# A change to a kernel

A Trainium2 kernel in raw Bass. Each change is traced through the code before it is run; then its result is given, and at the end why.

## The inputs

From the reference program:

~~~python
D_MODEL = 2048
BATCH = 1
SEQ = 256
DEPTH = 1
CHUNK = 64
HEAD_DIM = 128
EPS = 1e-6
A_HEADS = D_MODEL // HEAD_DIM
A_LEFT_CHUNKS = 8
A_BAND = (A_LEFT_CHUNKS + 1) * CHUNK
A_MAX_REL = 128
A_WIDTH = A_HEADS * HEAD_DIM
B_HEADS = D_MODEL // (2 * HEAD_DIM)
B_QK_WIDTH = B_HEADS * 2 * HEAD_DIM
B_V_WIDTH = B_HEADS * 2 * HEAD_DIM
Q_BLOCK = 128
C_WIDTH = D_MODEL
C_GROUPS = 16
CONV_K = 3
N_BRANCH = 3
D_FF = 4 * D_MODEL
IN_COLS = 3 * A_WIDTH + 2 * B_QK_WIDTH + B_V_WIDTH + 3 * C_WIDTH
kernel_name = "chunk_causal_hybrid_gated_trunk"
_drawn_inputs = setup_inputs
def setup_inputs(seed: int = 0) -> dict:
    key = jax.random.key(seed)
    ks = jax.random.split(key, 24)
    f32 = jnp.float32
    def nrm(k, shape, scale):
        return jax.random.normal(k, shape, f32) * scale
    D = D_MODEL
    return {
        "x": nrm(ks[0], (BATCH, SEQ, D), 1.0),
        "norm1_g": 1.0 + nrm(ks[1], (DEPTH, D), 0.02),
        "w_in": nrm(ks[2], (DEPTH, D, IN_COLS), D ** -0.5),
        "w_gate": nrm(ks[3], (DEPTH, D, N_BRANCH * D), D ** -0.5),
        "b_gate": nrm(ks[4], (DEPTH, N_BRANCH * D), 0.01),
        "a_qn_g": 1.0 + nrm(ks[5], (DEPTH, HEAD_DIM), 0.02),
        "a_kn_g": 1.0 + nrm(ks[6], (DEPTH, HEAD_DIM), 0.02),
        "a_rel_bias": nrm(ks[7], (DEPTH, A_HEADS, 2 * A_MAX_REL + 1), 0.1),
        "b_qn_g": 1.0 + nrm(ks[8], (DEPTH, HEAD_DIM), 0.02),
        "b_kn_g": 1.0 + nrm(ks[9], (DEPTH, HEAD_DIM), 0.02),
        "b_lq1": nrm(ks[10], (DEPTH, HEAD_DIM), 0.1),
        "b_lk1": nrm(ks[11], (DEPTH, HEAD_DIM), 0.1),
        "b_lq2": nrm(ks[12], (DEPTH, HEAD_DIM), 0.1),
        "b_lk2": nrm(ks[13], (DEPTH, HEAD_DIM), 0.1),
        "b_subln_g": 1.0 + nrm(ks[14], (DEPTH, 2 * HEAD_DIM), 0.02),
        "c_conv_w": nrm(ks[15], (DEPTH, CONV_K, C_WIDTH), CONV_K ** -0.5),
        "w_o": nrm(ks[16], (DEPTH, D, D), D ** -0.5),
        "norm2_g": 1.0 + nrm(ks[17], (DEPTH, D), 0.02),
        "w_mlp1": nrm(ks[18], (DEPTH, D, D_FF), D ** -0.5),
        "w_mlp2": nrm(ks[19], (DEPTH, D_FF, D), D_FF ** -0.5),
    }
def setup_inputs(seed=0):
    import zlib
    import numpy as np
    out = dict(_drawn_inputs(seed))
    spreads = {}
    factors = {'b_gate': 8.0,
     'a_qn_g': 8.0,
     'a_kn_g': 8.0,
     'a_rel_bias': 8.0,
     'b_qn_g': 6.439,
     'b_kn_g': 6.013,
     'b_subln_g': 7.569,
     'norm2_g': 3.45}
    for name, (base, spread) in spreads.items():
        noise = np.random.default_rng([zlib.crc32(name.encode()), seed]).standard_normal(out[name].shape)
        drawn = base * np.exp(spread * noise) if base else spread * noise
        out[name] = __import__('jax').numpy.asarray(drawn.astype(out[name].dtype))
    for name, factor in factors.items():
        out[name] = (out[name] * factor).astype(out[name].dtype)
    return out
~~~

## The kernel

This version passes the check below. Parts that the changes do not touch are left out, as marked.

~~~python
import math
from contextlib import ExitStack
import concourse.bass as bass
from concourse import mybir
def build_trunk(nc, x, norm1_g, w_in, w_gate, b_gate, a_qn_g, a_kn_g, a_rel_bias, b_qn_g, b_kn_g,
                b_lq1, b_lk1, b_lq2, b_lk2, b_subln_g, c_conv_w, w_o, norm2_g, w_mlp1, w_mlp2, out):
    F32, F32R = mybir.dt.float32, mybir.dt.float32r
    ALU, ACT, AX = mybir.AluOpType, mybir.ActivationFunctionType, mybir.AxisListType
    MUL, ADD, SUB = ALU.mult, ALU.add, ALU.subtract
    P = 128
    D = x.shape[2]
    NB = x.shape[1] // P
    T = NB * P
    N = 512
    KT = D // P
    STEPS = KT // 2
    HD = 128
    GROUPS = D // N
    NC = 12
    MAPS = N // HD
    KT4 = N // P
# ... lines 22 to 24 left out
    EXT = 384
# ... lines 26 to 29 left out
    RAW, RING = 4, 4
    AHEAD = RING - 1
    QUARTERS = w_mlp1.shape[2] // D
    WO0 = GROUPS * NC
    MLP0 = WO0 + GROUPS
    MC = 2 * GROUPS
    K_A, Q_A, V_A, G_A, K_B, Q_B, V_B, G_B, C_G, X_C, B_G, G_C = range(NC)
    PARTS = {K_A: (w_in, D), Q_A: (w_in, 0), V_A: (w_in, 2 * D), G_A: (w_gate, 0),
             K_B: (w_in, 4 * D), Q_B: (w_in, 3 * D), V_B: (w_in, 5 * D), G_B: (w_gate, D),
             C_G: (w_in, 7 * D), X_C: (w_in, 8 * D), B_G: (w_in, 6 * D), G_C: (w_gate, 2 * D)}
    def by_ktile(w):
        return w[0].rearrange("(k p) n -> p k n", p=P)
    ctx = ExitStack()
    with ctx:
        def sb(name, shape, dt=F32):
            return ctx.enter_context(nc.sbuf_tensor(name, shape, dt))
        def sem(name):
            return ctx.enter_context(nc.semaphore(name))
        act_in = sb("act_in", [P, 2, KT, T], F32R)
        act_mid = sb("act_mid", [P, 2, KT, T], F32R)
        raw = sb("raw", [P, RAW, 4, N])
        w_hi = sb("w_hi", [P, RING, 2, N], F32R)
        w_lo = sb("w_lo", [P, RING, 2, N], F32R)
        resid = sb("resid", [P, NB, D])
        kbuf = sb("kbuf", [P, NB, N])
        qbuf = sb("qbuf", [P, NB, N])
        vbuf = sb("vbuf", [P, NB, N])
# ... lines 57 to 63 stand in the diff
        conv_w = sb("conv_w", [P, 3, N])
        gate_b = sb("gate_b", [P, 3, N])
# ... lines 66 to 72 stand in the diff
        lam_v = vbuf[:, 0, :].rearrange("p (v d) -> p v d", v=4)
        lam2 = sb("lam2", [P, 2])
        lam_e = sb("lam_e", [P, 2])
        neg_lam = sb("neg_lam", [P, 1])
        ss_x = sb("ss_x", [P, NB, 4])
        ss_h = sb("ss_h", [P, NB, 4])
# ... lines 79 to 94 left out
        rel_ext = nc.dram_tensor("rel_ext", (D // HD, EXT), F32, kind="Internal")
        acc = [ctx.enter_context(nc.psum_tensor(f"acc{p}", [P, NB, N], F32)) for p in range(2)]
        side = [ctx.enter_context(nc.psum_tensor(f"side{p}", [P, 2 * N], F32)) for p in range(2)]
        s3 = sbuf_s[:, :].rearrange("p (m k) -> p m k", m=MAPS)
        scratch = sbuf_s[:, 0:NB * N]
        scratch2 = scratch.rearrange("p (b n) -> p b n", b=NB)
# ... lines 101 to 107 stand in the diff
        step_done = sem("step_done")
        acc_read = [sem(f"acc_read{p}") for p in range(2)]
# ... lines 110 to 116 stand in the diff
        rel_stored = sem("rel_stored")
        rel_loaded = sem("rel_loaded")
# ... lines 119 to 131 stand in the diff
        rx_done = sem("rx_done")
        kq_gain_done = sem("kq_gain_done")
# ... lines 134 to 143 left out
        k_hi = sem("k_hi")
        q_hi = sem("q_hi")
# ... lines 146 to 160 left out
        taps_done = sem("taps_done")
        tap_sum = sem("tap_sum")
# ... lines 163 to 169 stand in the diff
        rh_done = sem("rh_done")
        hid_squared = sem("hid_squared")
# ... lines 172 to 174 left out
        SIDE = [["kT_a", "scores_a", "pT_a", "kT_b", "scores_b", "pT_b", "mixT"],
                ["qT_a", "scores_a", "pT_a", "out_a", "qT_b", "scores_b", "out_b"]]
        FIRST_SIDE = GROUPS // 2
        def side_no(p, g, name):
            return g * len(SIDE[p]) + (FIRST_SIDE + SIDE[p].index(name) + 1)
        H2_SIDE = FIRST_SIDE + GROUPS * len(SIDE[0])
# ... lines 181 to 183 left out
        def read_no(chunk):
            return chunk // 2 + 1
# ... lines 186 to 189 left out
        def _(sp):
            def column(g, col=0):
                return g * N + col if isinstance(g, int) else (g + 1) * N + (col - N)
            def load_weights(w, chunk, n0):
                for q in range(RAW):
                    sp.wait_ge(lo_ready, (chunk - 1) * STEPS + 2 * q + 2)
                    sp.dma_start(raw[:, q, :, :], by_ktile(w)[:, 4 * q:4 * q + 4, bass.ds(n0, N)]) \
                        .then_inc(raw_full[q], 16)
            def load_down(w, chunk, f, n):
                wk = w[0].rearrange("(k p) n -> p k n", p=P)
                for q in range(RAW):
                    sp.wait_ge(lo_ready, (chunk - 1) * STEPS + 2 * q + 2)
                    sp.dma_start(raw[:, q, :, :], wk[:, bass.ds(f * KT + 4 * q, 4), n * N:(n + 1) * N]) \
                        .then_inc(raw_full[q], 16)
            def load_group_constants(g):
                first = isinstance(g, int) and g == 0
                if first:
                    sp.wait_ge(rel_stored, 16)
                else:
                    sp.wait_ge(side_read[1], side_no(1, g - 1, "scores_a"))
# ... lines 210 to 212 left out
                if not first:
                    sp.wait_ge(conv_done, g + 1)
                taps = c_conv_w[0, :, bass.ds(column(g), N)]
                sp.dma_start(conv_w[:, :, :], taps.partition_broadcast(P)).then_inc(taps_in, 16)
                if not first:
                    sp.wait_ge(gate_done, g * 3)
                bias = b_gate[0, :].rearrange("(j n) -> j n", j=3)[:, bass.ds(column(g), N)]
                sp.dma_start(gate_b[:, :, :], bias.partition_broadcast(P)).then_inc(gateb_in, 16)
            def group_chunks(g, chunks):
                for c in chunks:
                    if c == 1 and not (isinstance(g, int) and g == 0):
                        load_group_constants(g)
                    w, col = PARTS[c]
                    load_weights(w, chunk_of(g, c), column(g, col))
            xr = x[0].rearrange("(b p) d -> p b d", p=P)
            w, col = PARTS[0]
# ... lines 229 to 237 stand in the diff
                group_chunks(i, range(2, NC))
                group_chunks(i + 1, range(2))
# ... lines 240 to 248 stand in the diff
                for n in range(GROUPS):
                    load_down(w_mlp2, f * MC + (MLP0 + GROUPS + n), f, n)
            with sp.Fori(0, QUARTERS) as f:
                quarter(f)
            outr = out[0].rearrange("(b p) d -> p b d", p=P)
            for n in range(GROUPS):
                last = MLP0 + QUARTERS * MC - GROUPS + n
                sp.wait_ge(acc_read[last % 2], read_no(last))
                sp.dma_start(outr[:, :, n * N:(n + 1) * N], resid[:, :, n * N:(n + 1) * N]) \
                    .then_inc(stored, 16)
            sp.wait_ge(stored, 16 * GROUPS)
        @block.tensor
        def _(pe):
            def product(o, left, right, start=True, stop=True):
                nc.tensor.matmul(o, left[0], right[0], start=start, stop=False)
                nc.tensor.matmul(o, left[0], right[1], start=False, stop=False)
                return nc.tensor.matmul(o, left[1], right[0], start=False, stop=stop)
            def transpose_tile(pair, src):
                for t in range(KT4):
                    for b in range(NB):
                        last = nc.tensor.transpose(side[pair][:, t * T + b * P:t * T + (b + 1) * P],
                                                   src[:, b, t * P:(t + 1) * P], ident[:, :])
                return last
            def step(chunk, parity, s, act):
                pe.wait_ge(lo_ready, chunk * STEPS + (s + 1))
# ... lines 274 to 281 left out
            def free_acc(g, per, c):
                pe.wait_ge(acc_read[c % 2], acc_no(g, per, c) - 1)
            def start_side(pair, no):
                pe.wait_ge(side_read[pair], no - 1)
            def transpose_keys(g, c):
                no = side_no(0, g, "kT_a" if c == K_A else "kT_b")
# ... lines 288 to 293 left out
                last.then_inc(side_full[0], 1)
            def transpose_queries(g, c):
                no = side_no(1, g, "qT_a" if c == Q_A else "qT_b")
                start_side(1, no)
                pe.wait_ge(acc_read[c % 2], acc_no(g, NC, c))
                for m in range(MAPS):
                    for b in range(NB):
                        last = nc.tensor.transpose(side[1][:, m * T + b * P:m * T + (b + 1) * P],
                                                   qbuf[:, b, m * HD:(m + 1) * HD], ident[:, :])
                last.then_inc(side_full[1], 1)
            def scores(g, br):
# ... lines 305 to 316 stand in the diff
                pe.wait_ge(exp_done, g * 2 + 1)
                for t in list(range(8, 12)) + list(range(8)):
                    m, part = t // 3, t % 3
                    o = side[t // 8][:, (t % 8) * P:(t % 8 + 1) * P]
                    last = nc.tensor.transpose(o, s3[:, m, part * P:(part + 1) * P], ident[:, :])
                    if t == 11:
                        last.then_inc(side_full[1], 1)
                last.then_inc(side_full[0], 1)
            def transpose_probs_b(g):
                start_side(0, side_no(0, g, "pT_b"))
                pe.wait_ge(comb_done, g + 1)
                for t in range(6):
                    m, part = 2 * (t // 3), t % 3
                    last = nc.tensor.transpose(side[0][:, t * P:(t + 1) * P],
                                               s3[:, m, part * P:(part + 1) * P], ident[:, :])
                last.then_inc(side_full[0], 1)
            def values(g, br, heads, width):
                start_side(1, side_no(1, g, "out_" + br))
                pe.wait_ge(side_read[0], side_no(0, g, "pT_" + br))
                c = V_A if br == "a" else V_B
                pe.wait_ge(acc_read[c % 2], acc_no(g, NC, c))
                for h in range(heads):
                    cols = slice(h * width, (h + 1) * width)
# ... lines 340 to 345 left out
                last.then_inc(side_full[1], 1)
            def transpose_mix(g):
                start_side(0, side_no(0, g, "mixT"))
                pe.wait_ge(mix_done, g + 1)
                transpose_tile(0, mix).then_inc(side_full[0], 1)
            def group_chunks(g, chunks):
                first = isinstance(g, int) and g == 0
                for c in chunks:
                    for s in range(STEPS):
                        if s == 0 and not (first and c < 2):
                            free_acc(g, NC, c)
                        if (c, s) == (0, 5) and not first:
                            transpose_mix(g - 1)
                        elif (c, s) == (1, 5):
                            transpose_keys(g, K_A)
                        elif (c, s) == (2, 2):
                            transpose_queries(g, Q_A)
                        elif (c, s) == (3, 0):
                            scores(g, "a")
                        elif (c, s) == (4, 1):
                            transpose_probs_a(g)
                        elif (c, s) == (4, 5):
                            values(g, "a", MAPS, HD)
                        elif (c, s) == (5, 5):
                            transpose_keys(g, K_B)
                        elif (c, s) == (6, 2):
                            transpose_queries(g, Q_B)
                        elif (c, s) == (7, 0):
                            scores(g, "b")
                        elif (c, s) == (8, 1):
                            transpose_probs_b(g)
                        elif (c, s) == (8, 4):
                            values(g, "b", MAPS // 2, 2 * HD)
                        if first and c == 0:
                            if s % 2 == 0:
                                pe.wait_ge(side_read[s // 2 % 2], s // 4 + 1)
                            if s == 1:
                                transpose_x(1)
                            elif s == 2:
                                transpose_x(2)
                            elif s == 4:
                                transpose_x(3)
                        step(chunk_of(g, c), c % 2, s, act_in)
# ... lines 389 to 407 stand in the diff
                        free_acc(0, 2, WO0 + n)
                        if n == 0:
                            pe.wait_ge(side_read[0], side_no(0, GROUPS - 2, "mixT"))
                    if (n, s) == (0, 5):
                        transpose_mix(GROUPS - 1)
                    if (n, s) == (0, 6):
                        pe.wait_ge(side_read[0], side_no(0, GROUPS - 1, "mixT"))
# ... lines 415 to 417 left out
            def transpose_hidden(f, j):
                start_side(0, f * GROUPS + (HID_SIDE + j + 1))
                pe.wait_ge(acc_read[j % 2], f * (MC // 2) + read_no(MLP0 + j))
                transpose_tile(0, qbuf).then_inc(side_full[0], 1)
            def quarter_chunks(f, chunks):
                first = isinstance(f, int) and f == 0
                for j in chunks:
                    for s in range(STEPS):
                        if s == 0:
                            pe.wait_ge(acc_read[j % 2], f * (MC // 2) + (MLP0 + j) // 2)
                        if first and j == 0:
                            if s == 0:
                                pe.wait_ge(side_read[0], H2_SIDE + GROUPS - 1)
                            elif s == 3:
                                transpose_h2(GROUPS - 1)
                            elif s == 6:
                                pe.wait_ge(side_read[0], H2_SIDE + GROUPS)
                        if 1 <= j <= GROUPS and s == 2:
                            transpose_hidden(f, j - 1)
                        if j == GROUPS and s == 0:
                            pe.wait_ge(side_read[0], f * GROUPS + (HID_SIDE + GROUPS - 1))
                        if j == GROUPS and s == 6:
                            pe.wait_ge(side_read[0], f * GROUPS + (HID_SIDE + GROUPS))
# ... lines 441 to 445 left out
            quarter_chunks(QUARTERS - 1, range(1, MC))
        @block.scalar
# ... lines 448 to 454 stand in the diff
                                     ACT.Copy).then_inc(hi_ready, 1)
            def result_of(chunk):
                act.wait_ge(step_done, chunk * STEPS + STEPS)
            def evacuate(g, c, dst):
                result_of(chunk_of(g, c))
                nc.scalar.activation(dst[:, 0, :], acc[c % 2][:, 0, :], ACT.Copy, scale=r_x[:, 0:1])
                nc.scalar.activation(dst[:, 1, :], acc[c % 2][:, 1, :], ACT.Copy, scale=r_x[:, 1:2]) \
                    .then_inc(acc_read[c % 2], 1)
# ... lines 463 to 474 stand in the diff
                cols = slice(0, T) if b == 1 else slice(T, T + P)
                for m in range(MAPS):
                    i = b * MAPS + m
                    last = nc.scalar.activation(s3[:, m, cols], s3[:, m, cols], ACT.Exp,
# ... lines 479 to 481 left out
            def gate(g, c):
                act.wait_ge(acc_read[c % 2], acc_no(g, NC, c))
                nc.scalar.activation(gbuf[:, :, :], gbuf[:, :, :], ACT.Sigmoid).then_inc(gate_done, 1)
            def probs_out(g, br, tiles):
                act.wait_ge(side_full[0], side_no(0, g, "pT_" + br))
                nc.scalar.activation(pT[:, 0:tiles, :],
                                     side[0][:, 0:tiles * P].rearrange("p (t k) -> p t k", k=P),
                                     ACT.Copy).then_inc(side_read[0], 1)
            def square_sums_b(g):
                act.wait_ge(side_full[1], side_no(1, g, "out_b"))
                act.wait_ge(rsum_done, g * 2 + 2)
                for b in range(NB):
                    for h in range(2):
                        i = 2 * b + h
                        m = MAPS * b + 2 * h
                        cols = slice(b * N + h * 2 * HD, b * N + (h + 1) * 2 * HD)
                        last = nc.scalar.activation(scratch[:, cols], side[1][:, cols], ACT.Square,
                                                    scale=r_sum[:, m:m + 1],
                                                    accum_out=ss_b[:, i:i + 1])
                last.then_inc(ssb_done, 1)
            def shift_u(g):
                act.wait_ge(acc_read[X_C % 2], acc_no(g, NC, X_C))
                act.wait_ge(zero_rows, g + 1)
# ... lines 505 to 510 stand in the diff
                                     side[pair][:, :].rearrange("p (t k) -> p t k", t=KT4),
                                     ACT.Copy).then_inc(act_hi, 1)
            def group_chunks(g, chunks):
                first = isinstance(g, int) and g == 0
                for c in chunks:
                    for s in range(STEPS):
# ... lines 517 to 530 stand in the diff
                            if s == 1:
                                gate(g - 1, G_C)
                            elif s == 5:
                                split_high(0, side_no(0, g - 1, "mixT"), act_mid, g - 1)
# ... lines 535 to 550 left out
                        elif (c, s) == (4, 2):
                            act.wait_ge(conv_done, g + 1)
# ... lines 553 to 573 left out
                        elif (c, s) == (9, 0):
                            evacuate(g, C_G, kbuf)
# ... lines 576 to 590 stand in the diff
            group_chunks(0, [0])
            act.wait_ge(lam_sum, 1)
# ... lines 593 to 595 left out
            group_chunks(0, [1])
# ... lines 597 to 600 left out
            def x1_squares(n):
                act.wait_ge(acc_read[n % 2], read_no(WO0 + n))
# ... lines 603 to 608 left out
            for n in range(GROUPS):
                for s in range(STEPS):
                    round_weights(WO0 + n, s + AHEAD)
                    if (n, s) == (0, 1):
                        gate(GROUPS - 1, G_C)
                    elif (n, s) == (0, 5):
                        split_high(0, side_no(0, GROUPS - 1, "mixT"), act_mid, GROUPS - 1)
# ... lines 616 to 622 stand in the diff
                    last = nc.scalar.activation(qbuf[:, b, :], acc[j % 2][:, b, :], ACT.Relu,
                                                scale=r_h[:, b:b + 1])
                last.then_inc(acc_read[j % 2], 1)
            def square_hidden(f, j):
                act.wait_ge(side_full[0], f * GROUPS + (HID_SIDE + j + 1))
                nc.scalar.activation(kbuf[:, :, :], side[0][:, :].rearrange("p (b n) -> p b n", b=NB),
                                     ACT.Square).then_inc(hid_squared, 1)
            def hidden_high(f, j):
                act.wait_ge(hid_squared, f * GROUPS + (j + 1))
                nc.scalar.activation(act_mid[:, 0, j * KT4:(j + 1) * KT4, :],
                                     kbuf[:, :, :].rearrange("p b (t k) -> p (b t) k", k=T),
                                     ACT.Copy).then_inc(act_hi, 1)
            def quarter_chunks(f, chunks, last_quarter=False):
                first = isinstance(f, int) and f == 0
                for j in chunks:
                    for s in range(STEPS):
                        if not (last_quarter and j == MC - 1 and s + AHEAD >= STEPS):
                            round_weights(f * MC + (MLP0 + j), s + AHEAD)
                        if first and j == 0:
# ... lines 642 to 648 stand in the diff
                            elif s == 3:
                                square_hidden(f, j - 1)
# ... lines 651 to 658 left out
        def _(dve):
            def low_weights(chunk, i, reuse=True):
                q, half = i % STEPS // 2, i % 2
                dve.wait_ge(hi_ready, chunk * STEPS + (i + 1))
                if reuse:
                    dve.wait_ge(step_done, chunk * STEPS + (i - RING + 1))
                nc.vector.tensor_tensor(w_lo[:, i % RING, :, :], raw[:, q, 2 * half:2 * half + 2, :],
                                        w_hi[:, i % RING, :, :].bitcast(F32), SUB).then_inc(lo_ready, 1)
            def result_of(chunk):
                dve.wait_ge(step_done, chunk * STEPS + STEPS)
# ... lines 669 to 675 left out
            def keys_low(g, br):
                i = "ab".index(br)
                dve.wait_ge(side_full[0], side_no(0, g, "kT_" + br))
                dve.wait_ge(k_hi, g * 2 + (i + 1))
                nc.vector.scalar_tensor_tensor(
                    out=kT[:, 1, :, :], in0=side[0][:, :].rearrange("p (m t) -> p m t", m=MAPS),
                    scalar=kq_gain[:, i:i + 1], in1=kT[:, 0, :, :].bitcast(F32), op0=MUL, op1=SUB) \
# ... lines 683 to 691 stand in the diff
                    if br == "a":
                        dve.wait_ge(rel_ready, g + 1)
                pair, width = (0, T) if b == 1 else (1, P)
                dve.wait_ge(side_full[pair], side_no(pair, g, "scores_" + br))
                for m in range(MAPS):
# ... lines 697 to 705 left out
                last.then_inc(side_read[pair], 1)
            def row_max(g, br):
                dve.wait_ge(side_read[1], side_no(1, g, "scores_" + br))
# ... lines 709 to 716 left out
            def difference(g):
# ... lines 718 to 720 left out
                nc.vector.scalar_tensor_tensor(out=lam_ratio[:, :], in0=pairs[:, :, 0],
                                               scalar=neg_lam[:, 0:1], in1=rpairs[:, :, 1],
                                               op0=MUL, op1=MUL).then_inc(ratio_done, 1)
                dve.wait_ge(ratio_done, g + 1)
                for b in range(NB):
                    cols = slice(0, T) if b == 1 else slice(T, T + P)
# ... lines 727 to 732 left out
            def gate_sum(g, c, j):
# ... lines 734 to 739 left out
                last.then_inc(acc_read[c % 2], 1)
            def probs_out_a(g):
                dve.wait_ge(side_full[1], side_no(1, g, "pT_a"))
                nc.vector.tensor_copy(pT[:, 8:12, :], side[1][:, 0:N].rearrange("p (t k) -> p t k", k=P)) \
                    .then_inc(side_read[1], 1)
            def out_a(g, b):
                if b == 0:
                    dve.wait_ge(side_full[1], side_no(1, g, "out_a"))
                    dve.wait_ge(gate_done, g * 3 + 1)
                    dve.wait_ge(rsum_done, g * 2 + 1)
                for m in range(MAPS):
                    cols = slice(m * HD, (m + 1) * HD)
# ... lines 752 to 755 left out
                if b == 1:
                    last.then_inc(side_read[1], 1)
# ... lines 758 to 761 left out
            def out_b(g):
                dve.wait_ge(rstdb_done, g + 1)
                first_sums = r_sum[:, :].rearrange("p (i two) -> p i two", two=2)[:, :, 0]
                nc.vector.tensor_tensor(coef_b[:, :], first_sums, r_b[:, :], MUL).then_inc(coefb_done, 1)
                dve.wait_ge(coefb_done, g + 1)
                for b in range(NB):
                    for h in range(2):
                        i = 2 * b + h
                        cols = slice(b * N + h * 2 * HD, b * N + (h + 1) * 2 * HD)
# ... lines 771 to 773 left out
                last.then_inc(side_read[1], 1)
            def times(g, c, dst):
# ... lines 776 to 780 left out
                last.then_inc(acc_read[c % 2], 1)
            def add_c(g):
                dve.wait_ge(gate_done, g * 3 + 3)
                dve.wait_ge(acc_read[B_G % 2], acc_no(g, NC, B_G))
                nc.vector.tensor_tensor(kbuf[:, :, :], kbuf[:, :, :], gbuf[:, :, :], MUL) \
                    .then_inc(gated_c, 1)
                dve.wait_ge(gated_c, g + 1)
# ... lines 788 to 793 stand in the diff
                tiles = bass.ds(n * KT4, KT4)
                nc.vector.tensor_tensor(dst[:, 1, tiles, :],
                                        side[pair][:, :].rearrange("p (t k) -> p t k", t=KT4),
                                        dst[:, 0, tiles, :].bitcast(F32), SUB).then_inc(side_read[pair], 1)
            def group_chunks(g, chunks):
                first = isinstance(g, int) and g == 0
                for c in chunks:
# ... lines 801 to 817 stand in the diff
                                mean_squares_x()
                            elif s == 7:
                                lambda_products()
# ... lines 821 to 849 left out
                        elif (c, s) == (4, 2):
                            dve.wait_ge(conv_done, g + 1)
# ... lines 852 to 879 left out
                        elif (c, s) == (10, 0):
                            dve.wait_ge(acc_read[C_G % 2], acc_no(g, NC, C_G))
                            times(g, X_C, kbuf)
# ... lines 883 to 896 stand in the diff
                dve.wait_ge(ssx_done, 1)
                nc.vector.tensor_scalar(ms_x[:, :], ms_x[:, :], 1.0 / D, EPS, MUL, ADD).then_inc(msx_done, 1)
            def extend_rel_rows():
                dve.wait_ge(rel_in, 16)
                nc.vector.tensor_copy(rel_rows[:, REL:EXT],
                                      rel_rows[:, REL - 1:REL].to_broadcast([D // HD, EXT - REL])) \
                    .then_inc(rel_rows_done, 1)
            def prepare_gains():
                dve.wait_ge(small_in, 16 * 10)
                for i in range(2):
# ... lines 907 to 913 stand in the diff
                for i in range(2):
                    nc.vector.tensor_tensor(lam_v[:, 2 * i, :], lam_v[:, 2 * i, :], lam_v[:, 2 * i + 1, :],
                                            MUL).then_inc(lam_prod, 1)
                dve.wait_ge(lam_prod, 2)
                nc.vector.tensor_reduce(lam2[:, :], lam_v[:, 0:4:2, :], AX.X, ADD).then_inc(lam_sum, 1)
            def negative_lambda():
                dve.wait_ge(lam_exp, 1)
                nc.vector.tensor_tensor(neg_lam[:, :], lam_e[:, 1:2], lam_e[:, 0:1], SUB) \
                    .then_inc(lam_diff, 1)
# ... lines 923 to 933 stand in the diff
            dve.wait_ge(conv_done, 1)
            dve.wait_ge(mask_ready, 1)
            with dve.Fori(0, GROUPS - 1) as i:
                group_chunks(i, range(2, NC))
                group_chunks(i + 1, range(2))
            group_chunks(GROUPS - 1, range(2, NC))
            def add_residual(chunk, parity, n):
                result_of(chunk)
# ... lines 942 to 955 stand in the diff
                    low_weights(WO0 + n, s + AHEAD)
                    if n == 0:
# ... lines 958 to 961 left out
                            add_c(GROUPS - 1)
                        elif s == 5:
# ... lines 964 to 975 stand in the diff
                    for s in range(STEPS):
                        if not (last_quarter and j == MC - 1 and s + AHEAD >= STEPS):
                            low_weights(f * MC + (MLP0 + j), s + AHEAD)
# ... lines 979 to 986 stand in the diff
                                    .then_inc(ssh_done, 1)
                                dve.wait_ge(ssh_done, 1)
# ... lines 989 to 995 stand in the diff
                            dve.wait_ge(act_hi, f * GROUPS + (HI0 + GROUPS + j))
                            tiles = slice((j - 1) * KT4, j * KT4)
                            nc.vector.tensor_tensor(
                                act_mid[:, 1, tiles, :],
                                kbuf[:, :, :].rearrange("p b (t k) -> p (b t) k", k=T),
                                act_mid[:, 0, tiles, :].bitcast(F32), SUB).then_inc(side_read[0], 1)
# ... lines 1002 to 1010 left out
        def _(pool):
            nc.gpsimd.memset(ident[:, :], 0.0).then_inc(ident_set, 1)
# ... lines 1013 to 1018 left out
            nc.gpsimd.memset(mask[0:CHUNK, T - CHUNK:T], NEG).then_inc(mask_ready, 1)
# ... lines 1020 to 1023 left out
            pool.dma_start(rel_rows[:, 0:REL], a_rel_bias[0]).then_inc(rel_in, 16)
# ... lines 1025 to 1027 left out
            for i, v in enumerate((b_lq1, b_lk1, b_lq2, b_lk2)):
                pool.dma_start(lam_v[:, i, :], v[0, :].partition_broadcast(P)).then_inc(small_in, 16)
# ... lines 1030 to 1033 left out
            pool.dma_start(rel_ext.ap(), rel_rows[:, :]).then_inc(rel_stored, 16)
            pool.wait_ge(msx_done, 1)
            rsqrt(r_x[:, :], ms_x[:, :], NB).then_inc(rx_done, 1)
            def square(g, c, src, e):
                pool.wait_ge(acc_read[c % 2], acc_no(g, NC, c))
                nc.gpsimd.tensor_tensor(scratch2, src[:, :, :], src[:, :, :], MUL).then_inc(sq_done, 1)
# ... lines 1040 to 1111 left out
~~~

## The check

Each version is built for the chip and then run in the instruction-level simulator with its race detector on. The run must end, and the outputs must be finite and agree with the reference within bounds. A version can fail by a data race, a semaphore race, a deadlock, NaN or inf, wrong values, a read of memory that it has not written, or a refusal by the build. The simulator fills memory that was never written with NaN and refuses most reads of bytes that still belong to an earlier tile.

## Change 1, to the kernel above

~~~diff
--- before.py
+++ after.py
@@ -57,7 +57,9 @@
         gbuf = sb("gbuf", [P, NB, N])
         mix = sb("mix", [P, NB, N])
         kT = act_mid[:, :, KT - MAPS:KT, :]
-        qT = sb("qT", [P, 2, MAPS, T], F32R)
+        qT = sb("qT", [P, 2, MAPS, P], F32R)
+        kT0 = sb("kT0", [P, MAPS, P])
+        qT0 = sb("qT0", [P, MAPS, P])
         sbuf_s = sb("scores", [P, MAPS * 3 * P])
         pbuf = sb("pbuf", [P, 4 * N])
         rel = sb("rel", [P, MAPS, 2 * P])
@@ -66,7 +68,9 @@
         sub_g = sb("sub_g", [P, 2, 2 * HD])
         mask = sb("mask", [P, 2 * P])
         ident = sb("ident", [P, P])
-        rel_rows = sb("rel_rows", [D // HD, EXT])
+        norm_rows = pbuf[0:2 * KT, 0:P]
+        norm_g = sb("norm_g", [P, 2, KT])
+        rel_rows = gbuf[0:D // HD, 0, 0:EXT]
         gains = sb("gains", [P, 4])
         kq_gain = sb("kq_gain", [P, 2])
         neg_half = sb("neg_half", [P, 8])
@@ -101,7 +105,6 @@
         pT = pbuf[:, 0:12 * P].rearrange("p (t k) -> p t k", t=12)
         u1 = pbuf[:, 0:NB * N].rearrange("p (b n) -> p b n", b=NB)
         u2 = pbuf[:, NB * N:2 * NB * N].rearrange("p (b n) -> p b n", b=NB)
-        scaled = [mix, gbuf]
         raw_full = [sem(f"raw_full{q}") for q in range(RAW)]
         hi_ready = sem("hi_ready")
         lo_ready = sem("lo_ready")
@@ -110,7 +113,11 @@
         side_full = [sem(f"side_full{p}") for p in range(2)]
         side_read = [sem(f"side_read{p}") for p in range(2)]
         act_hi = sem("act_hi")
+        first_raw = sem("first_raw")
         x_in = [sem(f"x_in{n}") for n in range(GROUPS)]
+        norm_in = sem("norm_in")
+        norm_turned = sem("norm_turned")
+        norm_ready = sem("norm_ready")
         small_in = sem("small_in")
         rel_in = sem("rel_in")
         rel_rows_done = sem("rel_rows_done")
@@ -119,13 +126,11 @@
         rel_ready = sem("rel_ready")
         taps_in = sem("taps_in")
         gateb_in = sem("gateb_in")
-        gain2_in = sem("gain2_in")
         ident_set = sem("ident_set")
         ident_ready = sem("ident_ready")
         mask_set = sem("mask_set")
         mask_ready = sem("mask_ready")
         half_ready = sem("half_ready")
-        x_scaled = sem("x_scaled")
         x_squared = sem("x_squared")
         ssx_done = sem("ssx_done")
         msx_done = sem("msx_done")
@@ -163,7 +168,6 @@
         conv_done = sem("conv_done")
         gated_c = sem("gated_c")
         mix_done = sem("mix_done")
-        x1_scaled = sem("x1_scaled")
         x1_squared = sem("x1_squared")
         ssh_done = sem("ssh_done")
         msh_done = sem("msh_done")
@@ -229,9 +233,14 @@
             for n in range(GROUPS):
                 cols = slice(n * N, (n + 1) * N)
                 sp.dma_start(resid[:, :, cols], xr[:, :, cols]).then_inc(x_in[n], 16)
-                sp.dma_start(pbuf[:, cols], norm1_g[0, cols].partition_broadcast(P)).then_inc(x_in[n], 16)
-                sp.dma_start(raw[:, n, :, :], by_ktile(w)[:, 4 * n:4 * n + 4, col:col + N]) \
-                    .then_inc(raw_full[n], 16)
+                if n == 0:
+                    sp.dma_start(raw[:, 0, 0:2, :], by_ktile(w)[:, 0:2, col:col + N]) \
+                        .then_inc(first_raw, 16)
+                    sp.dma_start(raw[:, 0, 2:4, :], by_ktile(w)[:, 2:4, col:col + N]) \
+                        .then_inc(raw_full[0], 16)
+                else:
+                    sp.dma_start(raw[:, n, :, :], by_ktile(w)[:, 4 * n:4 * n + 4, col:col + N]) \
+                        .then_inc(raw_full[n], 16)
             group_chunks(0, [1])
             load_group_constants(0)
             with sp.Fori(0, GROUPS - 1) as i:
@@ -240,9 +249,6 @@
             group_chunks(GROUPS - 1, range(2, NC))
             for n in range(GROUPS):
                 load_weights(w_o, WO0 + n, n * N)
-                if n == 0:
-                    sp.wait_ge(conv_done, GROUPS + 1)
-                    sp.dma_start(pbuf[:, :], norm2_g[0, :].partition_broadcast(P)).then_inc(gain2_in, 16)
             def quarter(f):
                 for j in range(GROUPS):
                     load_weights(w_mlp1, f * MC + (MLP0 + j), f * D + j * N)
@@ -305,12 +311,14 @@
                 name = "scores_" + br
                 pe.wait_ge(side_read[0], side_no(0, g, "kT_" + br))
                 pe.wait_ge(side_read[1], side_no(1, g, "qT_" + br))
-                for pair, queries, width in ((0, slice(P, T), T), (1, slice(0, P), P)):
-                    for m in range(MAPS):
-                        last = product(side[pair][:, m * width:(m + 1) * width],
-                                       [qT[:, part, m, queries] for part in range(2)],
-                                       [kT[:, part, m, 0:width] for part in range(2)])
-                    last.then_inc(side_full[pair], 1)
+                for m in range(MAPS):
+                    last = product(side[0][:, m * T:(m + 1) * T], [qT[:, part, m, :] for part in range(2)],
+                                   [kT[:, part, m, :] for part in range(2)])
+                last.then_inc(side_full[0], 1)
+                for m in range(MAPS):
+                    last = nc.tensor.matmul(side[1][:, m * P:(m + 1) * P], qT0[:, m, :], kT0[:, m, :],
+                                            start=True, stop=True)
+                last.then_inc(side_full[1], 1)
             def transpose_probs_a(g):
                 start_side(1, side_no(1, g, "pT_a"))
                 start_side(0, side_no(0, g, "pT_a"))
@@ -389,19 +397,24 @@
             def transpose_x(n):
                 if n >= 2:
                     start_side(n % 2, n // 2 + 1)
-                pe.wait_ge(x_scaled, n + 1)
-                transpose_tile(n % 2, scaled[n % 2]).then_inc(side_full[n % 2], 1)
+                pe.wait_ge(x_in[n], 16)
+                transpose_tile(n % 2, resid[:, :, n * N:(n + 1) * N]).then_inc(side_full[n % 2], 1)
             pe.wait_ge(ident_ready, 1)
+            pe.wait_ge(norm_in, 32)
+            nc.tensor.transpose(acc[1][:, 0, 0:2 * KT], norm_rows, ident[0:2 * KT, 0:2 * KT]) \
+                .then_inc(norm_turned, 1)
             transpose_x(0)
-            group_chunks(0, range(2))
+            group_chunks(0, [0])
+            pe.wait_ge(norm_ready, 1)
+            group_chunks(0, [1])
             with pe.Fori(0, GROUPS - 1) as i:
                 group_chunks(i, range(2, NC))
                 group_chunks(i + 1, range(2))
             group_chunks(GROUPS - 1, range(2, NC))
             def transpose_h2(n):
                 start_side(0, H2_SIDE + n + 1)
-                pe.wait_ge(x1_scaled, n + 1)
-                transpose_tile(0, gbuf).then_inc(side_full[0], 1)
+                pe.wait_ge(acc_read[n % 2], read_no(WO0 + n))
+                transpose_tile(0, resid[:, :, n * N:(n + 1) * N]).then_inc(side_full[0], 1)
             for n in range(GROUPS):
                 for s in range(STEPS):
                     if s == 0:
@@ -448,7 +461,10 @@
         def _(act):
             def round_weights(chunk, i, reuse=True):
                 q, half = i % STEPS // 2, i % 2
-                act.wait_ge(raw_full[q], (chunk + i // STEPS) * 16 + 16)
+                if reuse or i > 0:
+                    act.wait_ge(raw_full[q], (chunk + i // STEPS) * 16 + 16)
+                else:
+                    act.wait_ge(first_raw, 16)
                 if reuse:
                     act.wait_ge(step_done, chunk * STEPS + (i - RING + 1))
                 nc.scalar.activation(w_hi[:, i % RING, :, :], raw[:, q, 2 * half:2 * half + 2, :],
@@ -463,12 +479,14 @@
             def keys_out(g, br):
                 act.wait_ge(side_full[0], side_no(0, g, "kT_" + br))
                 i = "ab".index(br)
-                nc.scalar.activation(kT[:, 0, :, :], side[0][:, :].rearrange("p (m t) -> p m t", m=MAPS),
-                                     ACT.Copy, scale=kq_gain[:, i:i + 1]).then_inc(k_hi, 1)
+                keys = side[0][:, :].rearrange("p (m t) -> p m t", m=MAPS)
+                nc.scalar.activation(kT0[:, :, :], keys[:, :, 0:P], ACT.Copy, scale=kq_gain[:, i:i + 1])
+                nc.scalar.activation(kT[:, 0, :, :], keys, ACT.Copy, scale=kq_gain[:, i:i + 1]) \
+                    .then_inc(k_hi, 1)
             def queries_out(g, br):
                 act.wait_ge(side_full[1], side_no(1, g, "qT_" + br))
-                nc.scalar.activation(qT[:, 0, :, :], side[1][:, :].rearrange("p (m t) -> p m t", m=MAPS),
-                                     ACT.Copy).then_inc(q_hi, 1)
+                queries = side[1][:, :].rearrange("p (m t) -> p m t", m=MAPS)
+                nc.scalar.activation(qT[:, 0, :, :], queries[:, :, P:T], ACT.Copy).then_inc(q_hi, 1)
             def exponentials(g, br, b):
                 if b == 1:
                     act.wait_ge(max_done, g * 2 + ("ab".index(br) + 1))
@@ -505,6 +523,13 @@
                 for d, dst in ((1, u1), (2, u2)):
                     act.dma_start(dst[d:P, :, :], kbuf[0:P - d, :, :]).then_inc(shifted, 16)
                     act.dma_start(dst[0:d, 1, :], kbuf[P - d:P, 0, :]).then_inc(shifted, 16)
+            def split_high_scaled(pair, no, n, norm):
+                act.wait_ge(side_full[pair], no)
+                for t in range(KT4):
+                    k = n * KT4 + t
+                    last = nc.scalar.activation(act_in[:, 0, k, :], side[pair][:, t * T:(t + 1) * T],
+                                                ACT.Copy, scale=norm_g[:, norm, k:k + 1])
+                last.then_inc(act_hi, 1)
             def split_high(pair, no, dst, n):
                 act.wait_ge(side_full[pair], no)
                 nc.scalar.activation(dst[:, 0, bass.ds(n * KT4, KT4), :],
@@ -517,14 +542,14 @@
                         round_weights(chunk_of(g, c), s + AHEAD, reuse=not (first and c == 0 and s == 0))
                         if c == 0 and first:
                             if s == 1:
-                                split_high(1, 1, act_in, 1)
+                                split_high_scaled(1, 1, 1, 0)
                                 x_squares(1)
                             elif s == 2:
-                                split_high(0, 2, act_in, 2)
+                                split_high_scaled(0, 2, 2, 0)
                             elif s == 3:
                                 x_squares(2)
                             elif s == 4:
-                                split_high(1, 2, act_in, 3)
+                                split_high_scaled(1, 2, 3, 0)
                             elif s == 5:
                                 x_squares(3)
                         if c == 0 and not first:
@@ -576,15 +601,19 @@
                         elif (c, s) == (10, 1):
                             shift_u(g)
             def x_squares(n):
-                act.wait_ge(x_in[n], 32)
+                act.wait_ge(x_in[n], 16)
                 if n > 0:
                     act.wait_ge(x_squared, n)
                 for b in range(NB):
                     last = nc.scalar.activation(scratch2[:, b, :], resid[:, b, n * N:(n + 1) * N],
                                                 ACT.Square, accum_out=ss_x[:, b, n:n + 1])
                 last.then_inc(x_squared, 1)
+            for i, v in enumerate((norm1_g, norm2_g)):
+                act.dma_start(norm_rows[i * KT:(i + 1) * KT, :], v[0, :].rearrange("(k p) -> k p", p=P)) \
+                    .then_inc(norm_in, 16)
+            act.wait_ge(norm_ready, 1)
+            split_high_scaled(0, 1, 0, 0)
             round_weights(0, 0, reuse=False)
-            split_high(0, 1, act_in, 0)
             round_weights(0, 1, reuse=False)
             x_squares(0)
             round_weights(0, 2, reuse=False)
@@ -616,7 +645,7 @@
                     elif n > 0 and s == 1:
                         x1_squares(n - 1)
                     elif n > 0 and s == 3:
-                        split_high(0, H2_SIDE + n, act_in, n - 1)
+                        split_high_scaled(0, H2_SIDE + n, n - 1, 1)
             def relu_out(f, j):
                 result_of(f * MC + (MLP0 + j))
                 for b in range(NB):
@@ -642,7 +671,7 @@
                             if s == 1:
                                 x1_squares(GROUPS - 1)
                             elif s == 3:
-                                split_high(0, H2_SIDE + GROUPS, act_in, GROUPS - 1)
+                                split_high_scaled(0, H2_SIDE + GROUPS, GROUPS - 1, 1)
                         if 1 <= j <= GROUPS:
                             if s == 0:
                                 relu_out(f, j - 1)
@@ -683,9 +712,11 @@
                     .then_inc(side_read[0], 1)
             def queries_low(g, br):
                 dve.wait_ge(side_full[1], side_no(1, g, "qT_" + br))
+                queries = side[1][:, :].rearrange("p (m t) -> p m t", m=MAPS)
+                nc.vector.tensor_copy(qT0[:, :, :], queries[:, :, 0:P])
                 dve.wait_ge(q_hi, g * 2 + ("ab".index(br) + 1))
-                nc.vector.tensor_tensor(qT[:, 1, :, :], side[1][:, :].rearrange("p (m t) -> p m t", m=MAPS),
-                                        qT[:, 0, :, :].bitcast(F32), SUB).then_inc(side_read[1], 1)
+                nc.vector.tensor_tensor(qT[:, 1, :, :], queries[:, :, P:T], qT[:, 0, :, :].bitcast(F32),
+                                        SUB).then_inc(side_read[1], 1)
             def biased_scores(g, br, b):
                 if b == 1:
                     dve.wait_ge(rstd_done, g * 4 + (2 if br == "a" else 4))
@@ -788,6 +819,16 @@
                 dve.wait_ge(mixb_done, g + 1)
                 nc.vector.tensor_tensor(mix[:, :, :], mix[:, :, :], kbuf[:, :, :], ADD) \
                     .then_inc(mix_done, 1)
+            def split_low_scaled(pair, no, hi_no, n, norm):
+                dve.wait_ge(side_full[pair], no)
+                dve.wait_ge(act_hi, hi_no)
+                for t in range(KT4):
+                    k = n * KT4 + t
+                    last = nc.vector.scalar_tensor_tensor(
+                        out=act_in[:, 1, k, :], in0=side[pair][:, t * T:(t + 1) * T],
+                        scalar=norm_g[:, norm, k:k + 1], in1=act_in[:, 0, k, :].bitcast(F32),
+                        op0=MUL, op1=SUB)
+                last.then_inc(side_read[pair], 1)
             def split_low(pair, no, hi_no, dst, n):
                 dve.wait_ge(side_full[pair], no)
                 dve.wait_ge(act_hi, hi_no)
@@ -801,17 +842,14 @@
                     for s in range(STEPS):
                         low_weights(chunk_of(g, c), s + AHEAD, reuse=not (first and c == 0 and s == 0))
                         if c == 0 and first:
-                            if s == 0:
-                                scale_x(2)
-                            elif s == 1:
-                                split_low(1, 1, 2, act_in, 1)
+                            if s == 1:
+                                split_low_scaled(1, 1, 2, 1, 0)
                             elif s == 2:
-                                scale_x(3)
-                                split_low(0, 2, 3, act_in, 2)
+                                split_low_scaled(0, 2, 3, 2, 0)
                             elif s == 3:
                                 extend_rel_rows()
                             elif s == 4:
-                                split_low(1, 2, 4, act_in, 3)
+                                split_low_scaled(1, 2, 4, 3, 0)
                             elif s == 5:
                                 prepare_gains()
                             elif s == 6:
@@ -883,14 +921,6 @@
                         elif (c, s) == (11, 0):
                             dve.wait_ge(conv_done, g + 2)
                             times(g, B_G, kbuf)
-            def scale_x(n):
-                dve.wait_ge(x_in[n], 32)
-                if n >= 2:
-                    dve.wait_ge(side_full[n % 2], n // 2)
-                for b in range(NB):
-                    last = nc.vector.tensor_tensor(scaled[n % 2][:, b, :], resid[:, b, n * N:(n + 1) * N],
-                                                   pbuf[:, n * N:(n + 1) * N], MUL)
-                last.then_inc(x_scaled, 1)
             def mean_squares_x():
                 dve.wait_ge(x_squared, GROUPS)
                 nc.vector.tensor_reduce(ms_x[:, :], ss_x[:, :, :], AX.X, ADD).then_inc(ssx_done, 1)
@@ -907,7 +937,6 @@
                     nc.vector.scalar_tensor_tensor(out=kq_gain[:, i:i + 1], in0=gains[:, 2 * i:2 * i + 1],
                                                    scalar=SCALE, in1=gains[:, 2 * i + 1:2 * i + 2],
                                                    op0=MUL, op1=MUL).then_inc(kq_gain_done, 1)
-                dve.wait_ge(x_scaled, GROUPS)
                 nc.vector.tensor_scalar(sub_g[:, :, :], sub_g[:, :, :], 1.0 - LAMBDA_INIT, None, MUL) \
                     .then_inc(conv_done, 1)
             def lambda_products():
@@ -923,11 +952,13 @@
                 dve.wait_ge(lam_diff, 1)
                 nc.vector.tensor_scalar(neg_lam[:, :], neg_lam[:, :], LAMBDA_INIT, None, SUB) \
                     .then_inc(lam_done, 1)
-            scale_x(0)
+            dve.wait_ge(norm_turned, 1)
+            nc.vector.tensor_copy(norm_g[:, :, :].rearrange("p i k -> p (i k)"), acc[1][:, 0, 0:2 * KT]) \
+                .then_inc(norm_ready, 1)
+            dve.wait_ge(norm_ready, 1)
+            split_low_scaled(0, 1, 1, 0, 0)
             low_weights(0, 0, reuse=False)
-            split_low(0, 1, 1, act_in, 0)
             low_weights(0, 1, reuse=False)
-            scale_x(1)
             low_weights(0, 2, reuse=False)
             group_chunks(0, range(2))
             dve.wait_ge(lam_done, 1)
@@ -942,14 +973,6 @@
                 cols = slice(n * N, (n + 1) * N)
                 nc.vector.tensor_tensor(resid[:, :, cols], acc[parity][:, :, :], resid[:, :, cols], ADD) \
                     .then_inc(acc_read[parity], 1)
-            def scale_x1(n):
-                dve.wait_ge(acc_read[n % 2], read_no(WO0 + n))
-                if n > 0:
-                    dve.wait_ge(side_full[0], H2_SIDE + n)
-                for b in range(NB):
-                    last = nc.vector.tensor_tensor(gbuf[:, b, :], resid[:, b, n * N:(n + 1) * N],
-                                                   pbuf[:, n * N:(n + 1) * N], MUL)
-                last.then_inc(x1_scaled, 1)
             HI0 = 2 * GROUPS
             for n in range(GROUPS):
                 for s in range(STEPS):
@@ -964,12 +987,8 @@
                             split_low(0, side_no(0, GROUPS - 1, "mixT"), HI0, act_mid, GROUPS - 1)
                     elif s == 0:
                         add_residual(WO0 + n - 1, (n - 1) % 2, n - 1)
-                    elif s == 1:
-                        if n == 1:
-                            dve.wait_ge(gain2_in, 16)
-                        scale_x1(n - 1)
                     elif s == 4:
-                        split_low(0, H2_SIDE + n, HI0 + n, act_in, n - 1)
+                        split_low_scaled(0, H2_SIDE + n, HI0 + n, n - 1, 1)
             def quarter_chunks(f, chunks, last_quarter=False):
                 first = isinstance(f, int) and f == 0
                 for j in chunks:
@@ -979,8 +998,6 @@
                         if first and j == 0:
                             if s == 0:
                                 add_residual(MLP0 - 1, 1, GROUPS - 1)
-                            elif s == 1:
-                                scale_x1(GROUPS - 1)
                             elif s == 3:
                                 dve.wait_ge(x1_squared, GROUPS)
                                 nc.vector.tensor_reduce(ms_h[:, :], ss_h[:, :, :], AX.X, ADD) \
@@ -989,7 +1006,7 @@
                                 nc.vector.tensor_scalar(ms_h[:, :], ms_h[:, :], 1.0 / D, EPS, MUL, ADD) \
                                     .then_inc(msh_done, 1)
                             elif s == 4:
-                                split_low(0, H2_SIDE + GROUPS, HI0 + GROUPS, act_in, GROUPS - 1)
+                                split_low_scaled(0, H2_SIDE + GROUPS, HI0 + GROUPS, GROUPS - 1, 1)
                         elif j == 0 and s == 0:
                             add_residual(f * MC + (MLP0 - 1), 1, GROUPS - 1)
                         if 1 <= j <= GROUPS and s == 4:
~~~

### Trace

1. Hunks in order.
 - `qT` shrinks to `[P,2,MAPS,P]`. Plain fp32 `kT0` and `qT0` are new.
 - `norm_rows` is `pbuf[0:32, 0:128]`, `norm_g` is new, and `rel_rows` becomes a view of `gbuf`. `scaled` goes.
 - Semaphores `first_raw`, `norm_in`, `norm_turned` and `norm_ready` come in. `gain2_in`, `x_scaled` and `x1_scaled` go.
 - SP: the gain broadcasts go, and the first weight load splits in two.
 - PE: block 0 scores become one fp32 matmul per map. `transpose_x` and `transpose_h2` read `resid`, and a norm transpose goes into `acc[1]`.
 - ACT: `first_raw` wait, `kT0` write, half-width `queries_out`, `split_high_scaled`, norm DMAs.
 - DVE: `qT0` copy, `split_low_scaled`, `norm_g` copy. `scale_x` and `scale_x1` go.

2. Space. `rel_rows` gave back 384*4 = 1536 B and `qT` 4096 B. `kT0` and `qT0` take 2048 B each and `norm_g` 128 B. The total shrinks by 1408 B per partition.

3. Norm load. ACT issues two DMAs of `[16,128]` into rows 0..15 and 16..31, each `.then_inc(norm_in, 16)`. PE waits for 32, the full sum, so no partial count can satisfy it. The transpose takes `[32,128]` with `ident[0:32, 0:32]` into `acc[1][:, 0, 0:32]`, fp32 throughout. Row k column p is gain `k*128+p`, so `norm_g[p, i, k]` matches the k-tile of `act_in`. DVE waits `norm_turned`, copies, increments `norm_ready` and waits on it before using `norm_g`. ACT waits on it too.

4. Does chunk 1 overwrite `acc[1]` before DVE copies it? PE runs `group_chunks(0, [0])` on `acc[0]`, then `pe.wait_ge(norm_ready, 1)`, then chunk 1. That line closes it.

5. Start-up cycle? ACT needs `norm_ready`, which needs PE's transpose, which needs `ident_ready` and the ACT DMAs issued above the wait. PE then does `transpose_x(0)` after `x_in[0]` reaches 16. ACT splits (`act_hi` 1), and DVE's `split_low_scaled(0, 1, 1, 0, 0)` sets `side_read[0]` to 1. Only then come the weights. No wait points backwards.

6. First weights. `round_weights(0, 0, reuse=False)` reads `raw[:, 0, 0:2]` after `first_raw` 16. The call with i=1 reads `raw[:, 0, 2:4]` after `raw_full[0]` 16, which the second DMA alone raises. At s=0 the loop calls i=3 with `reuse=False`; `i > 0` takes the `raw_full[1]` branch. Chunk 1 waits for 32 on `raw_full[0]`, one load later. The counts hold.

7. Chunk 0 side slots. s=1: `transpose_x(1)` fills `side[1]`, number 1. s=2: PE has `side_read[1]` 1, and `transpose_x(2)` needs `side_read[0]` 1. s=4: `side_read[0]` 2, and `transpose_x(3)` needs `side_read[1]` 1. `act_hi` runs 1, 2, 3, 4, as DVE's arguments ask. `x_in` now totals 16, and both printed waiters ask for 16.

8. Scaled splits. ACT writes `act_in[:, 0, k, :]` as rounded x*g; DVE writes x*g minus that, with one PSUM and one SBUF tensor plus a pointer scalar. DVE waits `act_hi` before it reads that bank. The order is closed by `dve.wait_ge(act_hi, hi_no)`.

9. `rel_rows` in `gbuf`. Pool loads it, DVE extends it at s=3, and Pool's DMA stores it. The printed writers of `gbuf` come with the gates. `load_group_constants(0)` waits `rel_stored`, and `biased_scores` waits `rel_ready` before chunk 4's work, so the store precedes them if `rel_ready` follows the load; its increment is left out, as are the `gate_sum` call sites. `pbuf`: DVE passes `norm_ready` before it raises `conv_done` in `prepare_gains`, so the dropped `x_scaled` wait leaves no reader of `norm_rows` behind.

10. Second norm. `transpose_h2(n)` waits `read_no(WO0 + n)`, raised by `add_residual`, which wrote that `resid` slice. For n=3 that is `add_residual(MLP0 - 1, 1, 3)` at s=0, with the transpose at s=3. ACT's squares only read `resid`. `H2_SIDE` numbering is unchanged.

11. Block 0 scores. `qT0[:, m, :]` and `kT0[:, m, :]` are `[128,128]` fp32, and the output is `side[1][:, m*128:(m+1)*128]`, one bank. Each map starts and stops in one call, so no open group loses bits. `kT0` is written on ACT before the `k_hi` instruction. PE sees it through `keys_low`'s `side_read[0]`. `qT0` is written on DVE before the `side_read[1]` instruction in a strict FIFO. The branch b rewrites wait on transposes that PE issues after the branch a scores.

12. Do ACT and DVE now touch `side[1]` together? ACT: `act.wait_ge(side_full[1], ...)`, then it reads `queries[:, :, P:T]`. DVE: `dve.wait_ge(side_full[1], ...)`, then `nc.vector.tensor_copy(qT0[:, :, :], queries[:, :, 0:P])`, and only after that `dve.wait_ge(q_hi, ...)`. Formerly DVE's first read came after `q_hi`.
 With T=256, maps 0 and 1 occupy columns 0..511, bank 0, and maps 2 and 3 occupy bank 1. ACT reads columns 128..255 and 384..511 of bank 0; DVE reads 0..127 and 256..383 of the same bank, in all four quadrants.

13. Does anything order them? Both are released by the same increment, the last transpose in `transpose_queries`. ACT's completion raises `q_hi`, which DVE awaits too late; DVE's copy raises nothing ACT awaits. Each walks 512 elements per partition in the same order of maps, so the windows coincide when both engines are parked on `side_full[1]`. This recurs for both branches of every group.
 The Trainium skill's page "PSUM — Partial Sum Buffer" has ScalarE and VectorE on one bank and quadrant at once raise `PSUM_COLLISION`, reads against reads and disjoint columns included, with wrong data for the readers. No bytes are shared and neither access writes PSUM, so a detector that looks only for a write would stay silent. The skill does not say how the simulator treats the pair.

14. The same question for `keys_out`: both ACT reads precede `k_hi`, and `keys_low` waits on it. Closed there.

15. Weighing. Start-up, counts, shapes and the norm path close on printed lines. What remains is the unordered pair of reads of one PSUM bank in `queries_low` and `queries_out`, which the old wait order kept apart. It is expected to be reported as a bank conflict at the first `Q_A`. The doubt is that both accesses only read, so a check that ignores read pairs would let finite, correct values through.

Verdict before the run: it fails with a data race (chance of passing: 46 in 100).

### Result

The version failed with a data race.

~~~text
PsumBankConflict: PSUM bank conflict (core 0): DVE READ(side1) and the earlier Activation READ(side1) both use PSUM bank 6, partitions 0-31, and nothing orders them: the earlier instruction is Activation instruction #57 and engine DVE is only synchronized with Activation instructions through #56.
Prior Instruction I-6660 : ACT Activation wait:S[side_full1]>=R[Activation_tmp_6657] out=[dt.float32r@qT_set:[[1024, 128], [1, 512]]] in=[dt.float32@side1_set+128:[[1024, 128], [256, 4], [1, 128]], 0, 1, 0] func=ActivationFunctionType.Copy  update:S[q_hi]++1
Current Instruction I-8585 : DVE TensorCopy wait:S[side_full1]>=R[DVE_tmp_8582] out=[dt.float32@qT0_set:[[512, 128], [1, 512]]] in=[dt.float32@side1_set:[[1024, 128], [256, 4], [1, 128]]] 
  Fil
~~~

## Trying a fix

Steps 12 and 13 found this fault. DVE's TensorCopy into `qT0` and Activation instruction #57 both read `side1` in PSUM bank 6, and DVE is synchronized only through #56. The `q_hi` wait must precede the copy; the message is cut after these operands.

~~~diff
--- before.py
+++ after.py
@@ -714,6 +714,6 @@
                 dve.wait_ge(side_full[1], side_no(1, g, "qT_" + br))
                 queries = side[1][:, :].rearrange("p (m t) -> p m t", m=MAPS)
+                dve.wait_ge(q_hi, g * 2 + ("ab".index(br) + 1))
                 nc.vector.tensor_copy(qT0[:, :, :], queries[:, :, 0:P])
-                dve.wait_ge(q_hi, g * 2 + ("ab".index(br) + 1))
                 nc.vector.tensor_tensor(qT[:, 1, :, :], queries[:, :, P:T], qT[:, 0, :, :].bitcast(F32),
                                         SUB).then_inc(side_read[1], 1)
~~~

ACT raises `q_hi` on the instruction that reads `side[1]`, so both DVE reads now follow it. No cycle arises, since ACT needs only `side_full[1]` for that read, and no count or size changes. The remaining risk lies behind the first `Q_A`: the plain fp32 scores, the reuse of `gbuf` for `rel_rows`, whose later writers are partly left out, and the second norm. Those paths look ordered, so a pass is likely. Chance of passing: 87 in 100.

The patched version passed the check.

The patched version passed, so moving the `q_hi` wait above the copy cures the fault, and no second fault showed in this check; it was not run on a chip. What it gives up is the overlap of DVE's `qT0` copy with ACT's read, an overlap that the shared bank does not allow. The run did not test any other hunk alone. The forecast's remark on later writers of `gbuf` rested partly on left-out lines.

## Why change 1 failed

The rule, from the message and the Trainium skill's page "PSUM — Partial Sum Buffer", is that two engines may not use one bank and quadrant unordered, reads against reads included. Before the change, DVE's only read of this tile in `queries_low` followed the `q_hi` wait.

A chip would be harmed where the reads overlap: the page measured ScalarE-read with VectorE-read raising `PSUM_COLLISION` and returning wrong data. This kernel on a chip: not run.

The trace in hindsight. The forecast before the first run was right. Steps 12 and 13 decided it, and they hold.

The result settles the doubt of steps 13 and 15: the checker does report a pair of reads on disjoint columns. Step 15 placed the report at "the first `Q_A`". The message names no branch or group, so that is only likely.

Step 9 rested partly on left-out lines, the increment of `rel_ready` and the call sites of `gate_sum`. The run of the patched version raised no complaint there. The trace named no second fault, and the run showed none.

To carry over. When a PSUM access is added ahead of an existing cross-engine wait, check whether that wait was what kept another engine's access to the same bank and quadrant apart, even if both only read and their columns are disjoint.
